# A change to a kernel

A Trainium2 kernel in Tile for eight cores. Each change is traced through the code before it is run; then its result is given, and at the end why.

## The inputs

From the reference program:

~~~python
D_MODEL = 1024
BATCH = 1
SEQ = 1024
DEPTH = 1
CHUNK = 64
D_MIX = D_MODEL
A_WIDTH = 512
A_GROUPS = 4
A_GROUP_DIM = A_WIDTH // A_GROUPS
A_BLOCK = 128
B_HEADS = 8
B_HEAD_DIM = 64
B_WIDTH = B_HEADS * B_HEAD_DIM
B_KV_DIM = B_HEAD_DIM
IDX_HEADS = 8
IDX_DIM = 64
TOPK_MAX = 256
Q_BLOCK = 128
NORM_EPS = 1e-6
NEG = -1e30
IN_SIZES = (A_WIDTH, A_WIDTH, A_WIDTH,
            B_WIDTH, B_KV_DIM, B_KV_DIM, B_WIDTH,
            IDX_HEADS * IDX_DIM, IDX_DIM, IDX_HEADS)
D_IN = 3272
kernel_name = "hybrid_sgu_dsa_chunk_causal_block"
_drawn_inputs = setup_float32
def setup_float32(seed: int = 0) -> dict:
    key = jax.random.key(0)
    ks = jax.random.split(key, 11)
    f32 = jnp.float32
    return {
        "x": jax.random.normal(ks[0], (BATCH, SEQ, D_MODEL), f32),
        "norm_gain": 1.0 + 0.02 * jax.random.normal(ks[1], (DEPTH, D_MODEL), f32),
        "w_in": jax.random.normal(ks[2], (DEPTH, D_MODEL, D_IN), f32) * D_MODEL ** -0.5,
        "sgu_norm_gain": 1.0 + 0.02 * jax.random.normal(ks[3], (DEPTH, A_WIDTH), f32),
        "sgu_w": jax.random.normal(ks[4], (DEPTH, A_GROUPS, A_BLOCK, A_BLOCK), f32) * A_BLOCK ** -0.5,
        "sgu_b": 1.0 + 0.1 * jax.random.normal(ks[5], (DEPTH, A_GROUPS, A_BLOCK), f32),
        "q_norm_gain": 1.0 + 0.02 * jax.random.normal(ks[6], (DEPTH, B_HEAD_DIM), f32),
        "k_norm_gain": 1.0 + 0.02 * jax.random.normal(ks[7], (DEPTH, B_HEAD_DIM), f32),
        "idx_k_norm_gain": 1.0 + 0.02 * jax.random.normal(ks[8], (DEPTH, IDX_DIM), f32),
        "branch_norm_gain": 1.0 + 0.02 * jax.random.normal(ks[9], (DEPTH, D_MIX), f32),
        "w_out": jax.random.normal(ks[10], (DEPTH, D_MIX, D_MODEL), f32) * D_MIX ** -0.5,
    }
def setup_float32(seed=0):
    import zlib
    import numpy as np
    out = dict(_drawn_inputs(seed))
    spreads = {}
    factors = {'sgu_norm_gain': 8.0,
     'sgu_b': 2.994,
     'q_norm_gain': 8.0,
     'k_norm_gain': 8.0,
     'branch_norm_gain': 5.554}
    for name, (base, spread) in spreads.items():
        noise = np.random.default_rng([zlib.crc32(name.encode()), seed]).standard_normal(out[name].shape)
        drawn = base * np.exp(spread * noise) if base else spread * noise
        out[name] = __import__('jax').numpy.asarray(drawn.astype(out[name].dtype))
    for name, factor in factors.items():
        out[name] = (out[name] * factor).astype(out[name].dtype)
    return out
def setup_inputs():
    return {k: jnp.asarray(v).astype(jnp.bfloat16) for k, v in setup_float32(0).items()}
~~~

## The kernel

This version passes the check below.

~~~python
import numpy as np
import ml_dtypes
from statistics import NormalDist
import concourse.bass as bass
from concourse import mybir
from concourse.kernels.custom_comms.mesh import (
    tile_mesh_allgather_device,
    tile_mesh_alltoall_device,
)
F32 = mybir.dt.float32
F32R = mybir.dt.float32r
BF = mybir.dt.bfloat16
F16 = mybir.dt.float16
ACTF = mybir.ActivationFunctionType
ALU = mybir.AluOpType
AX = mybir.AxisListType
GROUPS = [list(range(8))]
NEG = -1e30
EPS = 1e-6
TOPK = 256
CAPS = [0.5, 0.2, 0.1, 0.05, 0.025]
DAMP = [1.0, 0.8, 0.7, 0.6, 0.5]
AIM = 243.5
def input_shard_spec():
    return {}
def _tables():
    bf = ml_dtypes.bfloat16
    ident = np.eye(128, dtype=np.float32)
    p = np.arange(128)
    em = np.zeros((128, 8, 128), np.float32)
    for b in range(8):
        for q in range(16):
            for h in range(8):
                em[b * 16 + q, b, h * 16 + q] = 1.0
    z = np.zeros((128, 240), np.float32)
    z[p, 112 + p % 16] = 1.0
    cb = np.concatenate([em.reshape(128, 1024), z], 1).astype(bf)
    q1 = (p[:, None] % 16 == p[None, :] % 16).astype(np.float32)
    bm = (p[:, None, None] // 16 == np.arange(8)[None, :, None]).astype(np.float32)
    bm = np.broadcast_to(bm, (128, 8, 8)).reshape(128, 64)
    hm = (p[:, None, None] // 16 == np.arange(8)[None, None, :]).astype(np.float32)
    hm = np.broadcast_to(hm, (128, 8, 8)).reshape(128, 64)
    iota = np.broadcast_to(255.0 - np.arange(24, dtype=np.float32), (128, 24))
    cf = np.concatenate([q1, bm, hm, iota], 1).astype(np.float32)
    corr = np.zeros((8, 128, 128), np.float32)
    adm = np.zeros((8, 128, 1024), np.float32)
    rows = np.zeros((8, 128, 32), np.float32)
    alibi = np.zeros((8, 1, 128), np.float32)
    nd = NormalDist()
    keys = np.arange(1024)
    for c in range(8):
        for i in range(128):
            h, r = i // 16, i % 16
            corr[c, i] = -2.0 * 2.0 ** -(h + 1) * np.maximum(p - (16 * c + r), 0)
            b = i // 16
            tok = 128 * b + 16 * c + r
            n = (tok // 64 + 1) * 64
            adm[c, i] = np.where(keys < n, 0.0, NEG)
            nb = 128.0 * (b + 1)
            if n > TOPK:
                zq = nd.inv_cdf(1 - AIM / n)
                f = nd.pdf(zq)
                kk = 1.0 / (n * f)
                cap = 3e38
            else:
                zq, kk, cap = 0.0, 0.0, -1e29
            rows[c, i, 0] = zq
            rows[c, i, 2] = cap
            rows[c, i, 3] = 512.0 / min(512.0, nb)
            for k, v in enumerate(CAPS):
                kd = DAMP[k] * kk
                rows[c, i, 4 + k] = v + AIM * kd
                rows[c, i, 10 + k] = -v + AIM * kd
                rows[c, i, 16 + k] = AIM * kd
                rows[c, i, 22 + k] = kd
        alibi[c, 0] = 128 * c + p
    pc = np.concatenate([corr, adm], 2).astype(bf)
    return (cb, cf, pc, ident.astype(bf), rows, alibi.astype(np.float16),
            ident.astype(np.float16))
def kernel(tc, ins, outs):
    nc = tc.nc
    x = ins["x"][0]
    w = ins["w_in"][0]
    wo = ins["w_out"][0]
    out = outs[0][0]
    t_cb, t_cf, t_pc, t_id, t_rows, t_alibi, t_id16 = _tables()
    d_cb = nc.inline_tensor(t_cb, name="d_cb")
    d_cf = nc.inline_tensor(t_cf, name="d_cf")
    d_pc = nc.inline_tensor(t_pc, name="d_pc")
    d_id = nc.inline_tensor(t_id, name="d_id")
    d_rows = nc.inline_tensor(t_rows, name="d_rows")
    d_alibi = nc.inline_tensor(t_alibi, name="d_alibi")
    d_id16 = nc.inline_tensor(t_id16, name="d_id16")
    pid = nc.sync.partition_id()
    E = mybir.EngineType
    sb = tc.sbuf_pool(name="sb", bufs=1)
    wk = tc.sbuf_pool(name="wk", bufs=2)
    pp = tc.psum_pool(name="pp", bufs=2)
    order = tc.manual_schedule(engines={E.PE, E.Activation, E.DVE, E.Pool, E.SP})
    with sb as sb, wk as wk, pp as pp, order:
        def S(shape, dt, name):
            return sb.tile(shape, dt, name=name)
        def W(shape, dt, tag, bufs=2):
            return wk.tile(shape, dt, name=tag, tag=tag, bufs=bufs)
        def MM(shape, dt=F32):
            return pp.tile(shape, dt, name="mm", tag="mm", bufs=2)
        def SC(shape, dt=F32):
            return pp.tile(shape, dt, name="sc", tag="sc", bufs=2)
        def powm(out_ap, in_ap, n):
            nc.gpsimd.tensor_tensor(out_ap, in_ap, mh[:, 0:n], ALU.pow)
        def wtile(a, b, name):
            tag = {"w_uv": "big16", "w_iq": "w8a", "w_az": "w8a", "w_q": "w8b"}.get(name, name)
            return sb.tile([128, 8, b - a], BF, name=name, tag=tag)
        def wload(eng, a, b, name, t=None):
            if t is None:
                t = wtile(a, b, name)
            eng.dma_start(out=t[:], in_=w[:, a:b].rearrange("(k p) n -> p k n", p=128))
            return t
        def bload(eng, ap, n, name):
            t = S([128, n], BF, name)
            eng.dma_start(out=t[:], in_=ap.partition_broadcast(128))
            return t
        def core(t):
            return t[bass.ds(pid, 1), :, :].rearrange("o p n -> (o p) n")
        idt = S([128, 128], BF, "idt")
        nc.scalar.dma_start(out=idt[:], in_=d_id[:, :])
        ident = idt[:]
        ng = S([8, 128], BF, "ng")
        nc.scalar.dma_start(out=ng[:], in_=ins["norm_gain"][0].rearrange("(k p) -> k p", p=128))
        xs = S([128, 1024], BF, "xs")
        xv = x.rearrange("(b c r) d -> c b r d", b=8, c=8, r=16)
        nc.sync.dma_start(out=xs[:], in_=xv[bass.ds(pid, 1), :, :, :].rearrange("o b r d -> (o b) r d"))
        xb = S([128, 1024], BF, "xb")
        nc.sync.dma_start(out=xb[:], in_=x[bass.ds(pid * 128, 128), :])
        w_ik = wload(nc.sync, 3200, 3272, "w_ik")
        w_iq = wload(nc.sync, 2688, 3200, "w_iq")
        w_kv = wload(nc.sync, 2048, 2176, "w_kv")
        w_q = wload(nc.sync, 1536, 2048, "w_q")
        fill = S([128, 512], BF, "fill")
        nc.vector.memset(fill[:], 0.0)
        fps = pp.tile([128, 512], F32, name="fps", tag="acc1", bufs=1)
        def warm(n, cols=512):
            for _ in range(n):
                nc.tensor.matmul(fps[:, 0:cols], lhsT=fill[:, 0:128], rhs=fill[:, 0:cols], start=True, stop=True, skip_group_check=True)
        mh = S([128, 8], F32, "mh")
        nc.gpsimd.memset(mh[:], -0.5)
        one1 = S([128, 1], F32, "one1")
        nc.gpsimd.memset(one1[:], 1.0)
        one2 = S([128, 1], F32, "one2")
        nc.gpsimd.tensor_tensor(one2[:], one1[:], mh[:, 0:1], ALU.pow)
        gik = bload(nc.gpsimd, ins["idx_k_norm_gain"][0], 64, "gik")
        gk = bload(nc.gpsimd, ins["k_norm_gain"][0], 64, "gk")
        id16 = S([128, 128], F16, "id16")
        nc.gpsimd.dma_start(out=id16[:], in_=d_id16[:, :])
        gq = bload(nc.gpsimd, ins["q_norm_gain"][0], 64, "gq")
        cf = S([128, 280], F32, "cf")
        nc.gpsimd.dma_start(out=cf[:], in_=d_cf[:, :])
        Q1 = cf[:, 0:128]
        BM = cf[:, 128:192].rearrange("p (a b) -> p a b", a=8)
        HM = cf[:, 192:256].rearrange("p (a b) -> p a b", a=8)
        IO = cf[:, 256:280]
        cb = S([128, 1264], BF, "cb")
        nc.gpsimd.dma_start(out=cb[:], in_=d_cb[:, :])
        EM = cb[:, 0:1024].rearrange("p (b m) -> p b m", b=8)
        Z = cb[:, 1024:1264]
        sendk = S([128, 256], BF, "sendk")
        nc.gpsimd.memset(sendk[64:128, 128:256], 0.0)
        send = S([128, 192], BF, "send")
        nc.gpsimd.memset(send[64:128, 0:128], 0.0)
        QT = S([65, 8, 8, 16], F16, "QT")
        for h in range(8):
            nc.gpsimd.memset(QT[64:65, :, h, :], 2.0 ** -(h + 1))
        mixes = [S([128, 4, 8, 16], BF, "mix%d" % i) for i in range(2)]
        for mx in mixes:
            nc.gpsimd.memset(mx[:], 0.0)
        ones = S([128, 128], F32, "ones")
        nc.gpsimd.memset(ones[:], 1.0 / 128)
        onesr = S([128, 128], F32R, "onesr")
        nc.gpsimd.tensor_copy(onesr[:], ones[:])
        idr = S([128, 128], F32R, "idr")
        nc.gpsimd.tensor_copy(idr[:], ident)
        gkq = S([128, 64], F32, "gkq")
        nc.gpsimd.tensor_tensor(gkq[:], gk[:], gq[:], ALU.mult)
        nc.sync.dma_start(out=send[64:65, 0:128].bitcast(F16), in_=core(d_alibi))
        rowc = S([128, 32], F32, "rowc")
        nc.sync.dma_start(out=rowc[:], in_=core(d_rows))
        pc = S([128, 1152], BF, "pc")
        nc.sync.dma_start(out=pc[:], in_=core(d_pc))
        corr = pc[:, 0:128]
        admt = pc[:, 128:1152]
        warm(9)
        g8p = pp.tile([128, 8], BF, name="g8p", tag="acc0", bufs=1)
        nc.tensor.transpose(g8p[:], ng[:], idt[0:8, 0:8])
        g8 = S([128, 8], F32, "g8")
        nc.vector.tensor_copy(g8[:], g8p[:])
        junk = S([128, 1024], BF, "junk")
        def transposes(xt):
            ps = MM([128, 8, 128], BF)
            for k in range(8):
                nc.tensor.transpose(ps[:, k, :], xt[:, k * 128:(k + 1) * 128], ident)
            return ps
        def msq(xt, nm):
            ms = S([128, 1], F32, "ms" + nm)
            nc.scalar.activation(junk[:], xt[:], ACTF.Square, scale=1.0 / 32.0, accum_out=ms[:])
            return ms
        def e2of(ms, nm):
            e2 = S([128, 1], F32, "e2" + nm)
            nc.vector.tensor_scalar(e2[:], ms[:], EPS, EPS, ALU.add, ALU.mult)
            return e2
        def rstdof(ms, nm):
            mse = S([128, 1], F32, "mse" + nm)
            nc.gpsimd.tensor_scalar(mse[:], ms[:], EPS, 1.0, ALU.add, ALU.mult)
            rstd = S([128, 1], F32, "rstd" + nm)
            powm(rstd[:], mse[:], 1)
            return rstd
        his = S([128, 8, 128], BF, "his")
        los = S([128, 8, 128], BF, "los")
        hib = S([128, 8, 128], BF, "hib")
        lob = S([128, 8, 128], BF, "lob")
        pts = transposes(xs)
        mss = msq(xs, "s")
        prs = []
        for hf in range(2):
            hs = slice(4 * hf, 4 * hf + 4)
            pr = W([128, 4, 128], F32, "prod")
            nc.vector.tensor_tensor(pr[:], pts[:, hs, :], g8[:, hs].unsqueeze(2).to_broadcast([128, 4, 128]), ALU.mult)
            nc.scalar.copy(his[:, hs, :], pr[:])
            prs.append(pr)
        ptb = transposes(xb)
        for hf in range(2):
            hs = slice(4 * hf, 4 * hf + 4)
            nc.vector.tensor_tensor(los[:, hs, :], prs[hf][:], his[:, hs, :], ALU.subtract)
        prs = []
        for hf in range(2):
            hs = slice(4 * hf, 4 * hf + 4)
            pr = W([128, 4, 128], F32, "prod")
            nc.vector.tensor_tensor(pr[:], ptb[:, hs, :], g8[:, hs].unsqueeze(2).to_broadcast([128, 4, 128]), ALU.mult)
            nc.scalar.copy(hib[:, hs, :], pr[:])
            prs.append(pr)
        msb = msq(xb, "b")
        for hf in range(2):
            hs = slice(4 * hf, 4 * hf + 4)
            nc.vector.tensor_tensor(lob[:, hs, :], prs[hf][:], hib[:, hs, :], ALU.subtract)
        e2s = e2of(mss, "s")
        e2b = e2of(msb, "b")
        def proj(ps, srcs, wt, a, b, first=True, last=True):
            n = 8 * len(srcs)
            i = 0
            for t in srcs:
                for k in range(8):
                    nc.tensor.matmul(ps, lhsT=t[:, k, :], rhs=wt[:, k, a:b], start=(first and i == 0), stop=(last and i == n - 1))
                    i += 1
        warm(9)
        piw = pp.tile([128, 8], F32, name="piw", tag="acc0", bufs=1)
        proj(piw[:], [his, los], w_ik, 64, 72)
        wi = S([128, 8], F32, "wi")
        nc.vector.tensor_copy(wi[:], piw[:])
        wd = S([128, 8, 8], F32, "wd")
        nc.vector.tensor_tensor(wd[:], BM, wi[:].unsqueeze(1).to_broadcast([128, 8, 8]), ALU.mult)
        scq = SC([128, 1024])
        piq = scq[:, 0:512]
        proj(piq, [his], w_iq, 0, 512, last=False)
        sck = SC([128, 1024])
        pik = sck[:, 0:64]
        proj(pik, [hib, lob], w_ik, 0, 64)
        st6 = S([128, nc.vector.BN_STATS_DIM], F32, "st6")
        nc.vector.bn_stats(st6[:], pik)
        mv = S([128, nc.vector.BN_AGGR_DIM], F32, "mv")
        nc.vector.bn_aggr(mv[:], st6[:])
        vr = S([128, 1], F32, "vr")
        nc.vector.tensor_scalar(vr[:], mv[:, 1:2], e2b[:], None, ALU.add)
        rski = S([128, 1], F32, "rski")
        powm(rski[:], vr[:], 1)
        kig = S([128, 64], F32, "kig")
        nc.vector.scalar_tensor_tensor(kig[:], pik, mv[:, 0:1], gik[:], ALU.subtract, ALU.mult)
        pw = pp.tile([128, 8, 8], F32, name="pw", tag="acc0", bufs=1)
        nc.tensor.matmul(pw[:].rearrange("p a b -> p (a b)"), lhsT=Q1, rhs=wd[:].rearrange("p a b -> p (a b)"), start=True, stop=True)
        wm = S([128, 8, 8], F32, "wm")
        nc.vector.tensor_tensor(wm[:], pw[:], HM, ALU.mult)
        wq = S([128, 8], F32, "wq")
        nc.vector.tensor_reduce(wq[:], wm[:], AX.X, ALU.add)
        wsg_ = S([128, 8], F32, "wsgn")
        nc.scalar.activation(wsg_[:], wq[:], ACTF.Sign)
        kih = S([128, 2, 64], BF, "kih")
        nc.vector.tensor_scalar(kih[:], kig[:].unsqueeze(1).to_broadcast([128, 2, 64]), rski[:], None, ALU.mult)
        kil = S([128, 64], BF, "kil")
        nc.vector.scalar_tensor_tensor(kil[:], kig[:], rski[:], kih[:, 0, :], ALU.mult, ALU.subtract)
        proj(piq, [los], w_iq, 0, 512, first=False)
        pkt = pp.tile([128, 2, 128], BF, name="pkt", tag="acc0", bufs=1)
        nc.tensor.transpose(pkt[:, 0, :], kih[:].rearrange("p a d -> p (a d)"), ident)
        nc.tensor.transpose(pkt[0:64, 1, :], kil[:], ident)
        nc.vector.tensor_copy(sendk[:, 0:128], pkt[:, 0, :])
        nc.vector.tensor_copy(sendk[0:64, 128:256], pkt[0:64, 1, :])
        GK = S([128, 8, 256], BF, "GK")
        tile_mesh_allgather_device(tc, GK[:], sendk[:], "R p f -> S p R f", replica_groups=GROUPS, stream="gk")
        rstdb = rstdof(msb, "b")
        rstds = rstdof(mss, "s")
        wab = S([128, 8], F32, "wab")
        nc.vector.tensor_tensor(wab[:], wq[:], wsg_[:], ALU.mult)
        ES = S([128, 8, 128], F32R, "ES")
        def es(b):
            nc.gpsimd.tensor_scalar(ES[:, b, :], Z[:, 112 - 16 * b:240 - 16 * b], wsg_[:, b:b + 1], None, ALU.mult)
        es(0)
        pkv = sck[:, 512:640]
        proj(pkv, [hib, lob], w_kv, 0, 128)
        qhl = S([128, 8, 2, 64], BF, "qhl")
        piq3 = piq.rearrange("p (h d) -> p h d", h=8)
        nc.scalar.copy(qhl[:, :, 0, :], piq3)
        nc.vector.tensor_tensor(qhl[:, :, 1, :], piq3, qhl[:, :, 0, :], ALU.subtract)
        ssk = S([128, 1], F32, "ssk")
        nc.scalar.activation(junk[:, 0:64], pkv[:, 0:64], ACTF.Square, scale=0.125, accum_out=ssk[:])
        QI = S([128, 8, 8, 16], BF, "QI")
        for hf in range(2):
            pqt = MM([128, 4, 128], BF)
            for h in range(4):
                nc.tensor.transpose(pqt[:, h, :], qhl[:, 4 * hf + h, :, :].rearrange("p a d -> p (a d)"), ident)
            ev = nc.vector.tensor_copy if hf else nc.scalar.copy
            ev(QI[:, :, 4 * hf:4 * hf + 4, :], pqt[:].rearrange("p h (b q) -> p b h q", b=8))
        nc.scalar.activation(send[:, 128:192], pkv[:, 64:128], ACTF.Copy, scale=rstdb[:])
        vk = S([128, 1], F32, "vk")
        nc.vector.tensor_scalar(vk[:], ssk[:], e2b[:], None, ALU.add)
        rsk = S([128, 1], F32, "rsk")
        powm(rsk[:], vk[:], 1)
        pq = MM([128, 512])
        proj(pq[:], [his], w_q, 0, 512, last=False)
        k16 = S([128, 64], F16, "k16")
        nc.vector.scalar_tensor_tensor(k16[:], pkv[:, 0:64], rsk[:], gkq[:], ALU.mult, ALU.mult)
        pkT = MM([64, 128], F16)
        nc.tensor.transpose(pkT[:], k16[:], id16[:])
        nc.vector.tensor_copy(send[0:64, 0:128].bitcast(F16), pkT[:])
        G = S([128, 8, 192], BF, "G")
        tile_mesh_allgather_device(tc, G[:], send[:], "R p f -> S p R f", replica_groups=GROUPS, stream="kv")
        w_uv = wtile(0, 1024, "w_uv")
        w_o = S([128, 8, 1024], BF, "w_o")
        nc.gpsimd.tensor_copy(w_uv[0:1, 0, 0:1], send[0:1, 0:1])
        for b in range(1, 8):
            es(b)
        gbr = S([128, 1024], BF, "gbr")
        gsg = S([128, 512], BF, "gsg")
        wsg = S([128, 4, 128], BF, "wsg")
        bsg4 = S([4, 128], BF, "bsg4")
        wload(nc.sync, 0, 1024, "w_uv", w_uv)
        nc.sync.dma_start(out=wsg[:], in_=ins["sgu_w"][0].rearrange("g i j -> i g j"))
        nc.sync.dma_start(out=bsg4[:], in_=ins["sgu_b"][0])
        nc.sync.dma_start(out=gsg[:], in_=ins["sgu_norm_gain"][0].partition_broadcast(128))
        w_az = wload(nc.sync, 1024, 1536, "w_az")
        nc.sync.dma_start(out=gbr[:], in_=ins["branch_norm_gain"][0].partition_broadcast(128))
        units = [(b, 0, min(512, 128 * b + 128)) for b in range(8)] + [(b, 512, 128 * b - 384) for b in range(4, 8)]
        acc = [pp.tile([128, 512], F32, name="acc%d" % i, tag="acc%d" % i, bufs=1) for i in range(2)]
        pend = []
        def combine(b, c0, cw, R):
            nc.tensor.matmul(acc[c0 // 512][:, 0:cw], lhsT=ES[:, b, :], rhs=R[:, 0:cw],
                             start=(b == 0 and c0 == 0) or (b == 4 and c0 == 512), stop=(b == 7), skip_group_check=True)
        s = S([128, 1024], F32, "s")
        def stats():
            st = S([128, nc.vector.BN_STATS_DIM], F32, "sst")
            nc.vector.bn_stats(st[:], acc[0][:])
            sa = S([128, nc.vector.BN_AGGR_DIM], F32, "ssa")
            nc.vector.bn_aggr(sa[:], st[:])
            mu = S([128, 1], F32, "mu")
            nc.vector.tensor_tensor(mu[:], sa[:, 0:1], rowc[:, 3:4], ALU.mult)
            e2 = S([128, 1], F32, "se2")
            nc.vector.scalar_tensor_tensor(e2[:], sa[:, 0:1], sa[:, 0:1], sa[:, 1:2], ALU.mult, ALU.add)
            m2 = S([128, 1], F32, "m2")
            nc.vector.tensor_tensor(m2[:], mu[:], mu[:], ALU.mult)
            va = S([128, 1], F32, "va")
            nc.vector.scalar_tensor_tensor(va[:], e2[:], rowc[:, 3:4], m2[:], ALU.mult, ALU.subtract)
            va2 = S([128, 1], F32, "va2")
            nc.gpsimd.tensor_scalar(va2[:], va[:], 1e-30, 0.0, ALU.max, ALU.add)
            rs = S([128, 1], F32, "rs")
            powm(rs[:], va2[:], 1)
            return mu, rs
        lg = None
        for i, (b, c0, cw) in enumerate(units):
            lg = SC([128, 512]) if i % 3 else MM([128, 512])
            lgv = lg[:, 0:cw]
            R = W([128, 512], F32R, "R", bufs=5)
            j0, j1 = c0 // 128, (c0 + cw) // 128
            qb = QI[:, b, :, :].rearrange("p h q -> p (h q)")
            nc.tensor.matmul(lgv, lhsT=qb, rhs=GK[:, j0:j1, 0:128], start=True, stop=False)
            nc.tensor.matmul(lgv, lhsT=qb[0:64, :], rhs=GK[0:64, j0:j1, 128:256], start=False, stop=True)
            if i % 2 == 0 or i == 11:
                nc.scalar.activation(R[:, 0:cw], lgv, ACTF.Relu, scale=wab[:, b:b + 1])
            else:
                nc.vector.tensor_scalar(R[:, 0:cw], lgv, 0.0, wab[:, b:b + 1], ALU.max, ALU.mult)
            pend.append((b, c0, cw, R))
            if len(pend) > 2:
                combine(*pend.pop(0))
            if i == 10:
                mu, rs = stats()
                nc.vector.tensor_tensor(s[:, 0:512], acc[0][:], admt[:, 0:512], ALU.add)
        while pend:
            combine(*pend.pop(0))
        VV = S([128, 8, 2, 64], BF, "VV")
        nc.gpsimd.tensor_copy(VV[:], G[:, :, 128:192].unsqueeze(2).to_broadcast([128, 8, 2, 64]))
        nc.scalar.preload_act_table_set("gelu_apprx_tanh_and_others")
        pv = SC([128, 4, 128])
        proj(pv[:].rearrange("p g c -> p (g c)"), [hib], w_uv, 512, 1024)
        pb4 = MM([128, 4], BF)
        nc.tensor.transpose(pb4[:], bsg4[:], ident[0:4, 0:4])
        bsg = S([128, 4], F32, "bsg")
        nc.scalar.copy(bsg[:], pb4[:])
        pws = MM([128, 4, 128], BF)
        for g in range(4):
            nc.tensor.transpose(pws[:, g, :], wsg[:, g, :], ident)
        WT = S([128, 4, 128], BF, "WT")
        nc.scalar.copy(WT[:], pws[:])
        nc.gpsimd.memset(WT[64:128, :, 0:64], 0.0)
        vg = S([128, 4, 128], F32, "vg")
        vs = S([128, 8], F32, "vs")
        for g in range(4):
            nc.scalar.activation(vg[:, g, :], pv[:, g, :], ACTF.Gelu_apprx_tanh, scale=rstdb[:], accum_out=vs[:, g:g + 1])
        proj(pq[:], [los], w_q, 0, 512, first=False)
        for g in range(4):
            nc.scalar.activation(junk[:, 0:128], vg[:, g, :], ACTF.Square, accum_out=vs[:, 4 + g:5 + g])
        sq = W([128, 8, 64], F32, "sq", 1)
        pq3 = pq[:].rearrange("p (h d) -> p h d", h=8)
        nc.scalar.activation(sq[:], pq3, ACTF.Square, scale=0.125)
        pu = SC([128, 512])
        proj(pu[:], [hib], w_uv, 0, 512)
        w_bz = wload(nc.sync, 2176, 2688, "w_bz")
        nc.sync.dma_start(out=w_o[:], in_=wo.rearrange("(k p) n -> p k n", p=128))
        ug = S([128, 512], F32, "ug")
        nc.scalar.activation(ug[:], pu[:], ACTF.Gelu_apprx_tanh, scale=rstdb[:])
        vs2 = S([128, 8], F32, "vs2")
        nc.gpsimd.tensor_scalar(vs2[:], vs[:], 1.0 / 128, 0.0, ALU.mult, ALU.add)
        vmm = S([128, 4], F32, "vmm")
        nc.gpsimd.tensor_tensor(vmm[:], vs2[:, 0:4], vs2[:, 0:4], ALU.mult)
        vvv = S([128, 4], F32, "vvv")
        nc.gpsimd.tensor_tensor(vvv[:], vs2[:, 4:8], vmm[:], ALU.subtract)
        vve = S([128, 4], F32, "vve")
        nc.gpsimd.tensor_scalar(vve[:], vvv[:], 0.0, EPS, ALU.max, ALU.add)
        vrs = S([128, 4], F32, "vrs")
        powm(vrs[:], vve[:], 4)
        vmr = S([128, 4], F32, "vmr")
        nc.gpsimd.tensor_tensor(vmr[:], vs2[:, 0:4], vrs[:], ALU.mult)
        vmn = S([128, 4], F32, "vmn")
        nc.gpsimd.tensor_scalar(vmn[:], vmr[:], -1.0, 0.0, ALU.mult, ALU.add)
        pza = SC([128, 512])
        proj(pza[:], [hib], w_az, 0, 512)
        nc.vector.tensor_tensor(s[:, 512:1024], acc[1][:], admt[:, 512:1024], ALU.add)
        s16 = S([128, 1024], F16, "s16")
        nit = len(CAPS)
        th = S([128, 8], F32, "th")
        nc.vector.scalar_tensor_tensor(th[:, 0:1], mu[:], rs[:], rowc[:, 0:1], ALU.mult, ALU.add)
        nc.vector.tensor_scalar(s16[:], s[:], rs[:], -60000.0, ALU.mult, ALU.max)
        thm = S([128, 8], F32, "thm")
        cnt = S([128, 8], F32, "cnt")
        stp = S([128, 8], F32, "stp")
        GE = S([128, 1024], BF, "GE")
        ssq = S([128, 8], F32, "ssq")
        vq = S([128, 8], F32, "vq")
        rsq = S([128, 8], F32, "rsq")
        q16 = S([128, 8, 64], F16, "q16")
        for i in range(nit + 1):
            cur = th[:, i:i + 1]
            nc.vector.tensor_scalar(GE[:], s16[:], cur, None, ALU.is_ge, ALU.add, accum_out=cnt[:, i:i + 1])
            if i == nit:
                break
            nc.vector.tensor_scalar(thm[:, i:i + 1], cur, rowc[:, 16 + i:17 + i], None, ALU.subtract)
            nc.vector.tensor_scalar(stp[:, i:i + 1], cnt[:, i:i + 1], rowc[:, 22 + i:23 + i], rowc[:, 4 + i:5 + i], ALU.mult, ALU.min)
            nc.vector.scalar_tensor_tensor(th[:, i + 1:i + 2], stp[:, i:i + 1], rowc[:, 10 + i:11 + i], thm[:, i:i + 1], ALU.max, ALU.add)
            if i == 3:
                nc.vector.tensor_reduce(ssq[:], sq[:], AX.X, ALU.add)
                nc.vector.tensor_scalar(vq[:], ssq[:], e2s[:], 64.0, ALU.add, ALU.mult)
                powm(rsq[:], vq[:], 8)
        nc.vector.tensor_tensor(q16[:], pq3, rsq[:].unsqueeze(2).to_broadcast([128, 8, 64]), ALU.mult)
        pzb = SC([128, 512])
        proj(pzb[:], [his], w_bz, 0, 512)
        pQT = MM([64, 8, 128], F16)
        for h in range(8):
            nc.tensor.transpose(pQT[:, h, :], q16[:, h, :], id16[:])
        vn = S([128, 4, 128], F32, "vn")
        vb = S([128, 4, 128], BF, "vb")
        sv = S([128, 4, 128], F32, "sv")
        ya = S([128, 4, 128], F32, "ya")
        ssy = S([128, 4], F32, "ssy")
        sye = S([128, 4], F32, "sye")
        yrs = S([128, 4], F32, "yrs")
        ma = S([128, 4, 128], F32, "ma")
        mab = S([128, 4, 128], BF, "mab")
        sza = S([128, 512], F32, "sza")
        szb = S([128, 512], F32, "szb")
        zga = S([128, 512], F32, "zga")
        zgb = S([128, 512], BF, "zgb")
        def fl(t, hf):
            return t[:, 2 * hf:2 * hf + 2, :].rearrange("p g c -> p (g c)")
        def a_vn(hf):
            for g in (2 * hf, 2 * hf + 1):
                nc.scalar.activation(vn[:, g, :], vg[:, g, :], ACTF.Identity, scale=vrs[:, g:g + 1], bias=vmn[:, g:g + 1])
            nc.gpsimd.tensor_tensor(fl(vb, hf), fl(vn, hf), gsg[:, 256 * hf:256 * hf + 256], ALU.mult)
        def a_sg(hf):
            psg = MM([128, 2, 128])
            for k in range(2):
                nc.tensor.matmul(psg[:, k, :], lhsT=WT[:, 2 * hf + k, :], rhs=vb[:, 2 * hf + k, :], start=True, stop=True)
            for k in range(2):
                g = 2 * hf + k
                nc.scalar.activation(sv[:, g, :], psg[:, k, :], ACTF.Identity, bias=bsg[:, g:g + 1])
            nc.gpsimd.tensor_tensor(fl(ya, hf), ug[:, 256 * hf:256 * hf + 256], fl(sv, hf), ALU.mult)
        def a_rms(hf):
            gs = slice(2 * hf, 2 * hf + 2)
            for g in (2 * hf, 2 * hf + 1):
                nc.scalar.activation(junk[:, 0:128], ya[:, g, :], ACTF.Square, scale=128.0 ** -0.5, accum_out=ssy[:, g:g + 1])
            nc.gpsimd.tensor_tensor(fl(ma, hf), fl(ya, hf), zga[:, 256 * hf:256 * hf + 256], ALU.mult)
            nc.gpsimd.tensor_scalar(sye[:, gs], ssy[:, gs], EPS, 1.0, ALU.add, ALU.mult)
            powm(yrs[:, gs], sye[:, gs], 2)
        def a_mab(hf):
            gs = slice(2 * hf, 2 * hf + 2)
            nc.gpsimd.tensor_tensor(mab[:, gs, :], ma[:, gs, :], yrs[:, gs].unsqueeze(2).to_broadcast([128, 2, 128]), ALU.mult)
        den = S([128, 8], F32, "den")
        d2 = S([128, 8], F32R, "d2")
        nmx = S([128, 8], F32, "nmx")
        ob = S([128, 1024], BF, "ob")
        every = sb.tile([128, 8, 1024], BF, name="every", tag="big16")
        chunk = {0: 0, 1: 0, 2: 2, 3: 2, 4: 4, 5: 4, 6: 4, 7: 4}
        M = S([128, 1024], BF, "M")
        obank = {}
        tiles = {}
        def filler(ps, nf, cols=512):
            for _ in range(nf):
                nc.tensor.matmul(ps[:, 0:cols], lhsT=fill[:, 0:128], rhs=fill[:, 0:cols], start=True, stop=True, skip_group_check=True)
        def scores(b, ps, msk):
            n = 128 * (b + 1)
            qb = QT[:, b, :, :].rearrange("p h q -> p (h q)")
            for c0 in range(0, n, 512):
                cw = min(512, n - c0)
                j0, j1 = c0 // 128, (c0 + cw) // 128
                nc.tensor.matmul(ps[:, c0:c0 + cw], lhsT=qb, rhs=G[0:65, j0:j1, 0:128].bitcast(F16), start=True, stop=False, skip_group_check=True)
                if c0 + cw == n:
                    nc.tensor.matmul(ps[:, n - 128:n], lhsT=ident, rhs=corr, start=False, stop=False, skip_group_check=True)
                nc.tensor.matmul(ps[:, c0:c0 + cw], lhsT=EM[:, b, :], rhs=msk[:, c0:c0 + cw], start=False, stop=True, skip_group_check=True)
            tiles[b] = ps
        def soft(b):
            n = 128 * (b + 1)
            ps = tiles[b]
            nc.vector.tensor_reduce(nmx[:, b:b + 1], ps[:, 0:n], AX.X, ALU.max, negate=True)
            P = W([128, 1024], BF, "P", bufs=3)
            nc.scalar.activation(P[:, 0:n], ps[:, 0:n], ACTF.Exp, bias=nmx[:, b:b + 1], accum_out=den[:, b:b + 1])
            tiles[b] = P
        def turn(b, evac):
            P = tiles[b]
            pT = MM([128, 8, 128], BF)
            for j in range(b + 1):
                nc.tensor.transpose(pT[:, j, :], P[:, 128 * j:128 * j + 128], ident)
            PT = W([128, 8, 128], BF, "PT", bufs=3)
            evac(PT[:, 0:b + 1, :], pT[:, 0:b + 1, :])
            tiles[b] = PT
        def values(b):
            PT = tiles[b]
            c = chunk[b]
            if c not in obank:
                obank[c] = pp.tile([128, 4, 128], F32, name="o%d" % c, tag="acc%d" % (c == 4), bufs=1)
            o = obank[c][:, b - c, :]
            for j in range(b + 1):
                nc.tensor.matmul(o, lhsT=VV[:, j, :, :].rearrange("p a d -> p (a d)"), rhs=PT[:, j, :], start=(j == 0), stop=(j == b), skip_group_check=True)
        norms = {}
        def norm_a(b0, nb):
            bs = slice(b0, b0 + nb)
            o = obank[b0][:, 0:nb, :]
            nc.vector.scalar_tensor_tensor(d2[:, bs], den[:, bs], EPS * 128, den[:, bs], ALU.mult, ALU.mult)
            osq = W([128, 4, 128], F32R, "osq")
            nc.scalar.activation(osq[:, 0:nb, :], o, ACTF.Square)
            og = W([128, 4, 4, 16], F32, "og")
            ov = o.rearrange("p b (h e q) -> p h e b q", e=2, q=16)
            for e in range(2):
                r = slice(64 * e, 64 * e + 64)
                nc.vector.tensor_tensor(og[r, :, 0:nb, :], ov[r, :, e, :, :], GT[r, :, bs, :], ALU.mult)
            norms[b0] = (osq, og)
        def norm_b(b0, nb, mix):
            bs = slice(b0, b0 + nb)
            osq, og = norms[b0]
            pn = MM([128, 4, 128])
            nc.tensor.matmul(pn[:, 0:nb, :], lhsT=onesr[:], rhs=osq[:, 0:nb, :], start=True, stop=False, skip_group_check=True)
            for k in range(nb):
                b = b0 + k
                nc.tensor.matmul(pn[:, k, :], lhsT=d2[:, b:b + 1].to_broadcast([128, 128]), rhs=idr[:], start=False, stop=(k == nb - 1), skip_group_check=True)
            lnr = W([128, 4, 128], F32, "lnr")
            nc.scalar.activation(lnr[:, 0:nb, :], pn[:, 0:nb, :], ACTF.Ln)
            rT = W([128, 4, 128], F32, "rT")
            nc.scalar.activation(rT[:, 0:nb, :], lnr[:, 0:nb, :], ACTF.Exp, scale=-0.5)
            rv = rT[:, 0:nb, :].rearrange("p b (h e q) -> p h e b q", e=2, q=16)
            for e in range(2):
                r = slice(64 * e, 64 * e + 64)
                nc.vector.tensor_tensor(mix[r, :, bs, :], og[r, :, 0:nb, :], rv[r, :, e, :, :], ALU.mult)
        def base(i):
            nc.tensor.matmul(po[i][:], lhsT=ident, rhs=xs[:, 512 * i:512 * i + 512], start=True, stop=False, skip_group_check=True)
            for g in range(4):
                nc.tensor.matmul(po[i][:], lhsT=maL[:, g, :, :].rearrange("p r q -> p (r q)"), rhs=w_o[:, g, 512 * i:512 * i + 512], start=False, stop=False, skip_group_check=True)
        def project(mix):
            for i in range(2):
                for g in range(4):
                    nc.tensor.matmul(po[i][:], lhsT=mix[:, g, :, :].rearrange("p b q -> p (b q)"), rhs=w_o[:, 4 + g, 512 * i:512 * i + 512], start=False, stop=(g == 3), skip_group_check=True)
        def emit(b0, nb):
            rows = slice(16 * b0, 16 * (b0 + nb))
            nc.vector.tensor_copy(ob[rows, 0:512], po[0][rows, :])
            nc.scalar.copy(ob[rows, 512:1024], po[1][rows, :])
            tile_mesh_allgather_device(tc, every[rows, :, :], ob[rows, :], "R p f -> S p R f", replica_groups=GROUPS, stream="o%d" % b0)
        ovw = out.rearrange("(b c r) d -> b r c d", b=8, c=8, r=16)
        def store(b, eng):
            eng.dma_start(out=ovw[b], in_=every[16 * b:16 * b + 16, :, :])
        V, A = nc.vector.tensor_copy, nc.scalar.copy
        a_vn(0)
        a_vn(1)
        nc.scalar.activation(sza[:], pza[:], ACTF.Silu, scale=rstdb[:])
        nc.scalar.activation(szb[:], pzb[:], ACTF.Silu, scale=rstds[:])
        nc.gpsimd.tensor_tensor(zga[:], sza[:], gbr[:, 0:512], ALU.mult)
        nc.gpsimd.tensor_tensor(zgb[:], szb[:], gbr[:, 512:1024], ALU.mult)
        for hf in range(2):
            nc.scalar.copy(QT[0:64, :, 4 * hf:4 * hf + 4, :], pQT[:, 4 * hf:4 * hf + 4, :].rearrange("p h (b q) -> p b h q", b=8))
        nc.scalar.preload_act_table_set("natural_log_exp_and_others")
        fp2 = pp.tile([128, 512], F32, name="fp2", tag="acc0", bufs=1)
        filler(fp2, 7)
        s01 = pp.tile([128, 512], F32, name="s01", tag="acc1", bufs=1)
        scores(0, s01[:, 0:128], admt)
        scores(1, s01[:, 128:384], admt)
        a_sg(0)
        a_sg(1)
        filler(fp2, 3)
        s2 = S([128, 1024], F32, "s2")
        nc.vector.scalar_tensor_tensor(s2[:], GE[:], NEG, s[:], ALU.mult, ALU.add)
        cand = S([128, 64], F32, "cand")
        s2v = s2[:].rearrange("p (k e) -> p e k", e=8)
        for e in range(8):
            nc.vector.max(cand[:, 8 * e:8 * e + 8], s2v[:, e, :])
        v24 = S([128, 24], F32, "v24")
        for k in range(3):
            nc.vector.max(v24[:, 8 * k:8 * k + 8], cand[:])
            if k < 2:
                nxt = S([128, 64], F32, "cand%d" % k)
                nc.vector.match_replace(nxt[:], v24[:, 8 * k:8 * k + 8], cand[:], NEG)
                cand = nxt
                nc.vector.tensor_reduce(nmx[:, k:k + 1], tiles[k], AX.X, ALU.max, negate=True)
        for b in (0, 1):
            n = 128 * (b + 1)
            P = W([128, 1024], BF, "P", bufs=3)
            nc.scalar.activation(P[:, 0:n], tiles[b], ACTF.Exp, bias=nmx[:, b:b + 1], accum_out=den[:, b:b + 1])
            tiles[b] = P
        cc = S([128, 1], F32, "cc")
        nc.vector.tensor_scalar(cc[:], cnt[:, nit:nit + 1], 232.0, 255.0, ALU.max, ALU.min)
        j24 = S([128, 24], F32, "j24")
        tf = S([128, 1], F32, "tf")
        nc.vector.scalar_tensor_tensor(j24[:], IO, cc[:], v24[:], ALU.is_equal, ALU.mult, accum_out=tf[:])
        tf2 = S([128, 1], F32, "tf2")
        nc.vector.tensor_tensor(tf2[:], tf[:], rowc[:, 2:3], ALU.min)
        nc.vector.tensor_scalar(M[:], s[:], tf2[:], NEG, ALU.is_lt, ALU.mult)
        pgz = MM([128, 4, 128], BF)
        for g in range(4):
            nc.tensor.transpose(pgz[:, g, :], zgb[:, g * 128:(g + 1) * 128], ident)
        GT = S([128, 4, 8, 16], F32, "GT")
        nc.scalar.copy(GT[:].rearrange("p h b q -> p h (b q)"), pgz[:])
        filler(fp2, 2)
        pT = MM([128, 8, 128], BF)
        nc.tensor.transpose(pT[:, 0, :], tiles[0][:, 0:128], ident)
        for j in range(2):
            nc.tensor.transpose(pT[:, 1 + j, :], tiles[1][:, 128 * j:128 * j + 128], ident)
        PT = W([128, 8, 128], BF, "PT", bufs=3)
        nc.scalar.copy(PT[:, 0:3, :], pT[:, 0:3, :])
        tiles[0] = PT
        tiles[1] = PT[:, 1:3, :]
        a_rms(0)
        a_rms(1)
        a_mab(0)
        a_mab(1)
        fp3 = SC([128, 512])
        filler(fp3, 1)
        scores(7, SC([128, 1024]), M)
        soft(7)
        scores(6, SC([128, 1024]), M)
        values(0)
        values(1)
        pma = MM([128, 4, 128], BF)
        for g in range(4):
            nc.tensor.transpose(pma[:, g, :], mab[:, g, :], ident)
        maT = S([128, 8, 64], BF, "maT")
        nc.scalar.copy(maT[:].rearrange("p s (g q) -> p s g q", g=4), pma[:].rearrange("p g (s q) -> p s g q", s=8))
        maG = S([128, 8, 64], BF, "maG")
        tile_mesh_alltoall_device(tc, maG[:], maT[:], replica_groups=GROUPS)
        maL = S([128, 4, 8, 16], BF, "maL")
        nc.gpsimd.tensor_copy(maL[:], maG[:].rearrange("p r (g q) -> p g r q", g=4))
        soft(6)
        turn(7, V)
        scores(5, SC([128, 1024]), M)
        soft(5)
        values(7)
        norm_a(0, 2)
        turn(6, V)
        scores(4, SC([128, 1024]), M)
        soft(4)
        values(6)
        norm_b(0, 2, mixes[0])
        turn(5, V)
        scores(3, SC([128, 1024]), M)
        soft(3)
        values(5)
        turn(4, V)
        scores(2, MM([128, 512]), M)
        soft(2)
        values(4)
        norm_a(4, 4)
        po = [SC([128, 512])]
        base(0)
        turn(3, V)
        norm_b(4, 4, mixes[0])
        values(3)
        turn(2, V)
        values(2)
        norm_a(2, 2)
        po.append(SC([128, 512]))
        base(1)
        norm_b(2, 2, mixes[1])
        project(mixes[0])
        emit(4, 4)
        emit(0, 2)
        project(mixes[1])
        emit(2, 2)
        for b in (4, 5, 6, 7, 0, 1):
            store(b, nc.sync)
        store(2, nc.sync)
        store(3, nc.scalar)
~~~

## The check

Each version is built for the chip and then run in the instruction-level simulator with its race detector on. The run must end, and the outputs must be finite and agree with the reference within bounds. A version can fail by a data race, a semaphore race, a deadlock, NaN or inf, wrong values, a read of memory that it has not written, or a refusal by the build. The simulator fills memory that was never written with NaN and refuses most reads of bytes that still belong to an earlier tile. Tile gives a tile its slot at its first write; tiles of one tag take their slots in the order in which the code first writes them, while other ready work may be reordered; a deadlock over slots is found when the kernel is built.

## Change 1, to the kernel above

~~~diff
--- before.py
+++ after.py
@@ -3,6 +3,12 @@
 from statistics import NormalDist
 import concourse.bass as bass
 from concourse import mybir
+from concourse.libnrt import (
+    TRN2_NUM_CORES_PER_NODE,
+    PhysicalAddress,
+    get_dma_mask_from_physical,
+    logical_to_physical_core_id,
+)
 from concourse.kernels.custom_comms.mesh import (
     tile_mesh_allgather_device,
     tile_mesh_alltoall_device,
@@ -594,7 +600,6 @@
             rows = slice(16 * b0, 16 * (b0 + nb))
             nc.vector.tensor_copy(ob[rows, 0:512], po[0][rows, :])
             nc.scalar.copy(ob[rows, 512:1024], po[1][rows, :])
-            tile_mesh_allgather_device(tc, every[rows, :, :], ob[rows, :], "R p f -> S p R f", replica_groups=GROUPS, stream="o%d" % b0)
         ovw = out.rearrange("(b c r) d -> b r c d", b=8, c=8, r=16)
         def store(b, eng):
             eng.dma_start(out=ovw[b], in_=every[16 * b:16 * b + 16, :, :])
@@ -713,6 +718,20 @@
         emit(0, 2)
         project(mixes[1])
         emit(2, 2)
+        parts = [slice(64, 128), slice(0, 32), slice(32, 64)]
+        with tc.collective(replica_groups=GROUPS, shared_outs=[every[:]], sems=3, stream="out") as cc:
+            for arm in tc.SwitchCoreId([E.Pool], n=2 * TRN2_NUM_CORES_PER_NODE):
+                rank = arm.logical % 8
+                first = arm.logical - rank
+                phys = [logical_to_physical_core_id(first + r, arm.node_id_4, trn_type="TRN2") for r in range(8)]
+                masks = [get_dma_mask_from_physical(p, phys[0]) for p in phys]
+                dst = PhysicalAddress.from_phys(phys[0], node_id=arm.node_id_4)
+                for k, rows in enumerate(parts):
+                    cc.remote_dma(every[rows, rank, :], ob[rows, :], remote_sem=cc.sems[k],
+                                  pid=dst.pnc, routing_id=dst.rid, dma_engine_mask=masks[rank])
+                if rank == 0:
+                    for k, rows in enumerate(parts):
+                        cc.wait_inc(cc.sems[k], sum(bin(m).count("1") for m in masks), acquire=[every[rows, :, :]])
         for b in (4, 5, 6, 7, 0, 1):
             store(b, nc.sync)
         store(2, nc.sync)
~~~

### Trace

1. Hunks in order.
 (a) Four new names are imported from `concourse.libnrt`.
 (b) `emit` loses its `tile_mesh_allgather_device(... "o%d" % b0)`. It keeps the two copies of `po[0]` and `po[1]` into `ob[rows, ...]`.
 (c) After `emit(2, 2)` comes one `tc.collective` over `every`, with three semaphores and Pool arms selected by core id. Each arm issues three `remote_dma` calls, and the arm with `rank == 0` also issues three `wait_inc`. The twelve-line block rebinds `cc` and uses no new pool tile, tag or PSUM bank. The eight stores after it are untouched.

2. Row ranges. `emit(4, 4)` gives rows 64..128, `emit(0, 2)` gives 0..32 and `emit(2, 2)` gives 32..64. `parts = [slice(64, 128), slice(0, 32), slice(32, 64)]` has the same ranges in the same order, and together they cover 128 partitions. All of `ob` that is sent was written by `emit` in both column halves, so the source is complete.

3. Names. Does rebinding `cc` break the earlier tile `cc = S([128, 1], F32, "cc")`? Its last use is the `scalar_tensor_tensor(j24[:], IO, cc[:], ...)` line, traced earlier with the tile itself. No helper closes over `cc`. `rows` in the loop is local to `kernel`, and the `rows` in `emit` is its own local. This question closes.

4. Layout. The removed gather used "R p f -> S p R f", so `every[p, R, f]` held rank R's `ob[p, f]`. The new write is `every[rows, rank, :]` from `ob[rows, :]`: 64x1024, then 32x1024 twice, all bf16. With rank 0, 3 or 7 the second index is 0, 3 or 7. The eight senders touch disjoint columns, so no two remote writes meet. On the receiver all 128 x 8 x 1024 elements are named exactly once.

5. Destination. In each arm `first = arm.logical - rank`; for logical 11, rank is 3 and first is 8. `phys` lists the eight cores 8..15 and `dst` is built from `phys[0]`. So every send of every rank goes to rank 0 of its group. No other core is ever a destination. That differs from the removed code, whose result had an S axis: each of the eight cores received all eight blocks.

6. Semaphore counts. `masks[r]` is the mask from core r to `phys[0]`, and a sender uses `masks[rank]`. Rank 0 waits for the sum of the set bits in all eight masks, on `sems[k]` for part k. If each engine in a mask posts one increment, the sum is exactly the full count of eight sends, including rank 0's own. The Trainium skill says that each participating engine's last descriptor is a strongly ordered +1 and that only the full count means the data has landed. The wait is for the full total, so increments from different senders sharing one semaphore cannot satisfy it early. The three parts use three semaphores. How `remote_dma` counts engines that its shape leaves idle is not printed.

7. Hang. Ranks 1..7 issue no `wait_inc`, and no core sends to their semaphores. Rank 0 waits for sends that all eight cores issue unconditionally in their arms. No cycle shows in the printed lines. The ready exchange inside `tc.collective` is left out.

8. Slot reuse on the receiver. `every` has `tag="big16"`, which `w_uv` also uses through `wtile`, in a pool with `bufs=1`. Can a remote write land while rank 0 still reads `w_uv`? The last reader of `w_uv` is `proj(pu[:], [hib], w_uv, 0, 512)`. `shared_outs=[every[:]]` names the destination to the collective, the place where a ready signal would be tied to the slot. The signal's own lines are not printed. On rank 0 itself, the collective follows a chain through `ug`, `ya`, `ma` and `maL` into `po`, then `ob`, so its own reads of `w_uv` are long past. No fault is established here.

9. Operands. The source and destination of the DMAs are SBUF, and PSUM is not touched. Pool issues them, which is legal for a DMA. The last dimension is 1024 contiguous bf16. Dropping `emit`'s gathers removes only the waits for the earlier exchanges; `ob` is written once per range, so no write-after-read is left uncovered.

10. The reads after the block. `store` runs `eng.dma_start(out=ovw[b], in_=every[16 * b:16 * b + 16, :, :])` for b = 4, 5, 6, 7, 0, 1 and 2 on SP, and b = 3 on Activation. These lie outside the `SwitchCoreId` loop and carry no rank condition, so all eight cores execute them. On rank 0, `acquire=[every[rows, :, :]]` covers rows 64..128, then 0..32, then 32..64, so all eight stores read landed data.

11. The same reads on rank 3. Who writes `every` there? The only remaining writer in the code is `remote_dma(every[rows, rank, :], ...)`, and its `pid` and `routing_id` name rank 0. Rank 3's arm therefore changes rank 0's memory, not its own. The local slot `big16` was last filled by `wload(nc.sync, 0, 1024, "w_uv", w_uv)`, with 128 x 8 x 1024 bf16 values, the same size as `every`. The first store, b = 4, then reads partitions 64..80 of those bytes under the name `every`. They still belong to `w_uv`. The build sees a traced write of `every`, so it can accept the kernel, yet on ranks 1..7 no byte of the tile is produced.

12. Could a printed line make that harmless? The stores have no `rank == 0` guard, and no memset of `every` exists. Even if the bytes were let through, they are finite weights from `w_in`, and rank 3's `out` would hold weights instead of results. A pass would require both that the reading of old bytes is not flagged on those cores and that only rank 0's output is compared. Neither is visible in the code.

13. Weighing. Rank 0's path is consistent: layout, counts and acquires line up. The fault met first is on the seven other ranks, where the store of `every` reads the bytes of `w_uv` on every schedule. The comparison of values would come only later. The forecast is a refused read of another tile's data. The remaining doubt is whether the ranks that do not receive are examined at all.

Verdict before the run: it reads memory that it has not written, or goes out of bounds (chance of passing: 36 in 100).

### Result

The version read memory that it had not written, or went out of bounds.

~~~text
concourse.bass_interp.WorkerFailure: Worker process crashed during simulation: 2 (exit code 1), 3 (exit code 1), 4 (exit code 1), 5 (exit code 1), 6 (exit code 1)
Worker 2 raised RuntimeError: Attempt to read data for sbuf tensor every_673 (id: 145) accessed memory that's potentially conflicting with
- w_uv_406 (line 119, id: 75)
(The other workers' errors are in this exception's `raised`, and on stderr.)
~~~

## Trying a fix

Step 11 found it: worker 2's store reads `every_673` over bytes of `w_uv_406`, because `dst` always names `phys[0]`. The unconditional stores need a filled `every` on each core, so the repair sends to all of `phys` and announces each receiver's own count.

~~~diff
--- before.py
+++ after.py
@@ -725,12 +725,13 @@
                 first = arm.logical - rank
                 phys = [logical_to_physical_core_id(first + r, arm.node_id_4, trn_type="TRN2") for r in range(8)]
-                masks = [get_dma_mask_from_physical(p, phys[0]) for p in phys]
-                dst = PhysicalAddress.from_phys(phys[0], node_id=arm.node_id_4)
+                masks = [get_dma_mask_from_physical(p, phys[rank]) for p in phys]
                 for k, rows in enumerate(parts):
-                    cc.remote_dma(every[rows, rank, :], ob[rows, :], remote_sem=cc.sems[k],
-                                  pid=dst.pnc, routing_id=dst.rid, dma_engine_mask=masks[rank])
-                if rank == 0:
-                    for k, rows in enumerate(parts):
-                        cc.wait_inc(cc.sems[k], sum(bin(m).count("1") for m in masks), acquire=[every[rows, :, :]])
+                    for q in phys:
+                        dst = PhysicalAddress.from_phys(q, node_id=arm.node_id_4)
+                        cc.remote_dma(every[rows, rank, :], ob[rows, :], remote_sem=cc.sems[k],
+                                      pid=dst.pnc, routing_id=dst.rid,
+                                      dma_engine_mask=get_dma_mask_from_physical(phys[rank], q))
+                for k, rows in enumerate(parts):
+                    cc.wait_inc(cc.sems[k], sum(bin(m).count("1") for m in masks), acquire=[every[rows, :, :]])
         for b in (4, 5, 6, 7, 0, 1):
             store(b, nc.sync)
~~~

Each core receives eight blocks per part, in disjoint columns, and its stores wait for the sum of the masks into itself, so no byte of `w_uv` is read. The single collective and its three semaphores stay. New risks are 24 sends per arm instead of three, and a first fault that may have hidden a wrong count: a mask bit may not equal one increment. The closed read gap weighs more than these. Chance of passing: 62 in 100.

The patched version passed the check.

The run confirms that every core's stores now read landed blocks and that the announced counts hold in the simulator; the patched version was not run on a chip. The patch cures the fault. The single collective with three semaphores stays, but the change's single destination is given up: each arm issues 24 sends, and the exchange is again an all-gather. The new sends and the per-rank waits were tested only together.

## Why change 1 failed

The rule comes from the check: most reads of bytes that still belong to an earlier tile are refused, and the store's read of `every` is one of them. A tile has to be filled on each core that reads it, whether or not its slot is shared, because a write sent into another core's memory fills nothing locally. Before the change, the three gathers in `emit` filled `every` on all eight cores ahead of the unguarded stores.

On a chip the failing version would store bf16 weights as `out` on seven cores. Whether that harms depends on whether their outputs are used, which the code does not settle.

The trace in hindsight. Steps 5, 10 and 11 decided it. False: step 1, "The twelve-line block": the added block has 14 lines. False too: step 9, "removes only the waits for the earlier exchanges": the gathers were also what filled `every` on ranks 1..7. Step 7's "Rank 0 waits for sends" is loose: `wait_inc` here holds no engine; rank 0's later reads and writes of the acquired rows, and the end of the kernel, wait for the count. The doubt in step 13, whether non-receiving ranks are examined, is settled for their reads, on which the simulator stops; whether their outputs are compared stays open, since the patched version fills `every` on all eight cores. Step 8's slot-reuse question rested on unprinted lines of the collective; the patched version keeps `every` in "big16", receives on every core and passes with the race detector on. Step 6 left the counting of idle engines open; the patched version counts mask bits in the same way, for every receiver, and passes in the simulator.

To carry over. When an all-gather becomes a send to one rank, check each later read of the destination on the ranks that no longer receive, and which earlier tile last wrote its shared slot.
